# A change to a kernel

A Trainium2 kernel in Tile. Each change is traced through the code before it is run; then its result is given, and at the end why.

## The inputs

From the reference program:

~~~python
D_MODEL = 2048
BATCH = 1
SEQ = 256
DEPTH = 1
CHUNK = 64
HEAD_DIM = 128
MIX_WIDTH = D_MODEL
N_HEADS_FOX = MIX_WIDTH // (2 * HEAD_DIM)
N_HEADS_SB = MIX_WIDTH // (2 * HEAD_DIM)
WIDTH_FOX = N_HEADS_FOX * HEAD_DIM
WIDTH_SB = N_HEADS_SB * HEAD_DIM
IN_COLS = 3 * WIDTH_FOX + N_HEADS_FOX + 3 * WIDTH_SB
D_FF = ((8 * D_MODEL // 3 + 255) // 256) * 256
CONV_WIDTH = 3
Q_BLOCK = 128
EPS = 1e-6
kernel_name = "fox_stickbreak_hybrid_convffn"
_drawn_inputs = setup_inputs
def setup_inputs(seed: int = 0) -> dict:
    key = jax.random.key(seed)
    ks = jax.random.split(key, 14)
    nrm = jax.random.normal
    f32 = jnp.float32
    return {
        "x": nrm(ks[0], (BATCH, SEQ, D_MODEL), f32),
        "attn_norm": 1.0 + 0.02 * nrm(ks[1], (DEPTH, D_MODEL), f32),
        "w_in": nrm(ks[2], (DEPTH, D_MODEL, IN_COLS), f32) * D_MODEL ** -0.5,
        "b_forget": 3.0 + 0.5 * nrm(ks[3], (DEPTH, N_HEADS_FOX), f32),
        "q_norm": 1.0 + 0.02 * nrm(ks[4], (DEPTH, HEAD_DIM), f32),
        "k_norm": 1.0 + 0.02 * nrm(ks[5], (DEPTH, HEAD_DIM), f32),
        "out_norm_fox": 1.0 + 0.02 * nrm(ks[6], (DEPTH, WIDTH_FOX), f32),
        "out_norm_sb": 1.0 + 0.02 * nrm(ks[7], (DEPTH, WIDTH_SB), f32),
        "w_out": nrm(ks[8], (DEPTH, MIX_WIDTH, D_MODEL), f32) * MIX_WIDTH ** -0.5,
        "ffn_norm": 1.0 + 0.02 * nrm(ks[9], (DEPTH, D_MODEL), f32),
        "w_up": nrm(ks[10], (DEPTH, D_MODEL, 2 * D_FF), f32) * D_MODEL ** -0.5,
        "conv_w": nrm(ks[11], (DEPTH, CONV_WIDTH, 2 * D_FF), f32) * CONV_WIDTH ** -0.5,
        "conv_b": 0.02 * nrm(ks[12], (DEPTH, 2 * D_FF), f32),
        "w_down": nrm(ks[13], (DEPTH, D_FF, D_MODEL), f32) * D_FF ** -0.5,
    }
def setup_inputs(seed=0):
    import zlib
    import numpy as np
    out = dict(_drawn_inputs(seed))
    spreads = {}
    factors = {'q_norm': 6.291,
     'k_norm': 5.396,
     'out_norm_fox': 5.074,
     'out_norm_sb': 5.313,
     'ffn_norm': 4.844,
     'conv_b': 5.169}
    for name, (base, spread) in spreads.items():
        noise = np.random.default_rng([zlib.crc32(name.encode()), seed]).standard_normal(out[name].shape)
        drawn = base * np.exp(spread * noise) if base else spread * noise
        out[name] = __import__('jax').numpy.asarray(drawn.astype(out[name].dtype))
    for name, factor in factors.items():
        out[name] = (out[name] * factor).astype(out[name].dtype)
    return out
~~~

## The kernel

This version passes the check below. Parts that the changes do not touch are left out, as marked.

~~~python
from collections import deque
from contextlib import ExitStack
import concourse.bass as bass
import concourse.tile as tile
from concourse import mybir
from concourse._compat import with_exitstack
F32 = mybir.dt.float32
F32R = mybir.dt.float32r
AF = mybir.ActivationFunctionType
ALU = mybir.AluOpType
AX = mybir.AxisListType
P = 128
D = 2048
S = 256
NT = S // P
KT = D // P
HD = 128
NH = 8
WF = NH * HD
IN_COLS = 6 * WF + NH
DFF = 5632
NFT = DFF // P
EPS = 1e-6
BIG = -1.0e30
QSCALE = HD ** -0.5
C_ID, C_TRI, C_ONE = (P * i for i in range(3))
C_ROW = 3 * P
R_A, R_B, R_C, R_01, R_2, R_3, R_H = 0, 1, 2, 3, 4, 5, 6
C_MF = C_ROW + R_H + NH
C_MS, C_NTRI, C_NONE = (C_MF + P * i for i in range(1, 4))
C_COLS = C_MF + 4 * P
LOAD, SUM, SPLIT = 6, 4, 2
STAGGER = 3
FFN_PARTS = [(max(f, 0), f + 8) for f in range(-4, NFT - 4, 8)]
# ... lines 35 to 54 left out
):
# ... lines 56 to 59 left out
    of = out.rearrange("b s d -> (b s) d")
# ... lines 61 to 66 left out
    const = ctx.enter_context(tc.tile_pool(name="const", bufs=1))
    small = ctx.enter_context(tc.tile_pool(name="small", bufs=2))
    big = ctx.enter_context(tc.tile_pool(name="big", bufs=1))
    wraw = ctx.enter_context(tc.tile_pool(name="wraw", bufs=5))
    whi = ctx.enter_context(tc.tile_pool(name="whi", bufs=3))
    wlo = ctx.enter_context(tc.tile_pool(name="wlo", bufs=3))
    psb = ctx.enter_context(tc.tile_pool(name="psb", bufs=4, space=bass.MemoryType.PSUM))
    psu_ctx = ExitStack()
    psu = psu_ctx.enter_context(tc.tile_pool(name="psu", bufs=1, space=bass.MemoryType.PSUM))
    psa = None
    def f32(t):
        return t.bitcast(F32)
    NC2 = 2 * NFT
    cs = const.tile([P, C_MF], F32, name="cs")
    prow = const.tile([50, P], F32, name="prow")
    bf = const.tile([P, NH], F32, name="bf")
    pcol = const.tile([P, 50], F32, name="pcol")
    ga = const.tile([P, KT], F32, name="ga")
    gq = const.tile([P, 1], F32, name="gq")
    junk = const.tile([P, 512], F32, name="junk")
    ccol = const.tile([P, 4, NC2], F32, name="ccol")
    R2 = const.tile([P, S], F32, name="R2")
    rstd1 = const.tile([P, NT], F32, name="rstd1")
    nrstd1 = const.tile([P, NT], F32, name="nrstd1")
    hT = big.tile([P, KT, 2, S], F32R, name="hT")
    xp = xf.rearrange("(t p) d -> p t d", p=P)
    def region(name):
        c = ExitStack()
        return c, c.enter_context(tc.tile_pool(name=name, bufs=1, side="right"))
    x_ctx, x_pool = region("xa")
    x2 = x_pool.tile([P, NT, D], F32, name="xa")
    def load_x(k, n, queue=nc.sync):
        queue.dma_start(x2[:, :, k * P : (k + n) * P], xp[:, :, k * P : (k + n) * P])
    ident = cs[:, C_ID : C_ID + P]
    tri = cs[:, C_TRI : C_TRI + P]
    tri_one = cs[:, C_TRI : C_TRI + 2 * P]
    ones = cs[:, C_ONE : C_ONE + P]
    g_ffn = pcol[:, KT : 2 * KT]
    g_fox, g_sb = pcol[:, 2 * KT : 2 * KT + NH], pcol[:, 2 * KT + NH : 2 * KT + 2 * NH]
    g_q, g_k = pcol[:, 48:49], pcol[:, 49:50]
    def row(i):
        return cs[:, C_ROW + i : C_ROW + i + 1]
    actx = ExitStack()
    late = actx.enter_context(tc.tile_pool(name="late", bufs=1))
    at = actx.enter_context(tc.tile_pool(name="at", bufs=1))
    tmp = actx.enter_context(tc.tile_pool(name="tmp", bufs=2))
    def rows_tile(name):
        return late.tile([P, 512], F32, name=name, tag="rows", bufs=8)
    masks = rows_tile("masks")
    def load_parameters():
        r0 = KT
        for src, n in (
            (ffn_norm, KT), (out_norm_fox, NH), (out_norm_sb, NH), (q_norm, 1), (k_norm, 1)
        ):
            nc.sync.dma_start(prow[r0 : r0 + n, :], src[0].rearrange("(n p) -> n p", p=P))
            r0 += n
        nc.sync.dma_start(cs[:, P:], cst[:, P:C_MF])
        nc.sync.dma_start(masks, cst[:, C_MF:])
        nc.sync.dma_start(bf, b_forget.to_broadcast([P, NH]))
    def rsqrt(out_, ss, scale, n):
        a = small.tile([P, n], F32, name="rs_a", tag=f"rs_a{n}")
        y = small.tile([P, n], F32, name="rs_y", tag=f"rs_y{n}")
        u = small.tile([P, n], F32, name="rs_u", tag=f"rs_u{n}")
        dve.tensor_scalar(a, ss, scale, EPS, op0=ALU.mult, op1=ALU.add)
        yield
        yield
        act.activation(y, a, AF.Ln)
        act.activation(y, y, AF.Exp, scale=-0.5)
        dve.tensor_tensor(u, a, y, op=ALU.mult)
        dve.tensor_tensor(u, u, y, op=ALU.mult)
        dve.tensor_scalar(u, u, -0.5, 1.5, op0=ALU.mult, op1=ALU.add)
        dve.tensor_tensor(out_, y, u, op=ALU.mult)
    def columns(dst, rows, n):
        pp = psb.tile([P, 512], F32, name="pp", tag="t")
        nc.tensor.transpose(pp[:, :n], rows, ident[:n, :n])
        dve.tensor_copy(dst, pp[:, :n])
    def transposed(k):
        ps = psb.tile([P, 2, S], F32, name="ps_x", tag="t")
        for j in range(2):
            for t in range(NT):
                nc.tensor.transpose(
                    ps[:, j, t * P : (t + 1) * P], x2[:, t, (k + j) * P : (k + j + 1) * P], ident
                )
        return ps
    def split_tokens(ps, k, g):
        for j in range(2):
            i = k + j
            act.activation(hT[:, i, 0, :], ps[:, j, :], AF.Identity, scale=g[:, i : i + 1])
            dve.scalar_tensor_tensor(
                hT[:, i, 1, :], ps[:, j, :], g[:, i : i + 1], f32(hT[:, i, 0, :]),
                op0=ALU.mult, op1=ALU.subtract,
            )
    def squares(ss, c):
        for t in range(NT):
            act.activation(
                junk, x2[:, t, c * 512 : (c + 1) * 512], AF.Square, accum_out=ss[:, t, c : c + 1]
            )
    def token_factors(rstd, ss):
        ssum = small.tile([P, NT], F32, name="ssum", tag="ssum")
        dve.tensor_reduce(ssum, ss, axis=AX.X, op=ALU.add)
        yield from rsqrt(rstd, ssum, 1.0 / D, NT)
    steps, following, after, waiting, running, others = [], [], [], deque(), [], []
    hooks = {}
    ticks = [0, -STAGGER]
    turn = [0]
    def new_step(load, sums, prepare, matmuls, follow=None):
        steps.append((load, sums, prepare, matmuls, follow))
    def advance(tasks):
        tasks[:] = [g for g in tasks if next(g, g) is not g]
    def tick():
        ticks[0] += 1
        if waiting and ticks[0] - ticks[1] >= STAGGER:
            running.append(waiting.popleft())
            ticks[1] = ticks[0]
        advance(running)
        advance(others)
    def acc_tile(name):
        nonlocal psa
        if psa is None:
            psu_ctx.close()
            psa = ctx.enter_context(
                tc.tile_pool(name="psa", bufs=1, space=bass.MemoryType.PSUM, reuse_waits="tile")
            )
        turn[0] ^= 1
        return psa.tile([P, 2, 512], F32, name=name, tag=f"acc{turn[0]}")
    def bank_tile(name, slot):
        return psu.tile([P, 512], F32, name=name, tag=f"bank{slot}")
    def load(src):
        raw = wraw.tile([P, 2048], F32, name="w_raw", tag="w_raw")
        a, b = src.shape[1:]
        nc.sync.dma_start(raw[:, : a * b].rearrange("p (a b) -> p a b", a=a), src)
        return raw
    def split(raw, a, b):
        hi = whi.tile([P, 2048], F32R, name="w_hi", tag="w_hi")
        lo = wlo.tile([P, 2048], F32R, name="w_lo", tag="w_lo")
        n = a * b
        act.copy(hi[:, :n], raw[:, :n])
        dve.tensor_tensor(lo[:, :n], raw[:, :n], f32(hi[:, :n]), op=ALU.subtract)
        return (
            hi[:, :n].rearrange("p (a b) -> p a b", a=a),
            lo[:, :n].rearrange("p (a b) -> p a b", a=a),
        )
    def rows_of(w, k0, n, c0, cols):
        return w[k0 * P : (k0 + n) * P, c0 : c0 + cols].rearrange("(k p) c -> p k c", p=P)
    def in_three(accs, parts, n, lhs, starts, stops, cut=None, middle=None):
        hi, lo = parts
        order = [(i, l, hi) for i in range(n) for l in range(2)] + [(i, 0, lo) for i in range(n)]
        for j, (i, l, r) in enumerate(order):
            if middle and 2 * j == len(order):
                middle()
            for t, o in enumerate(accs):
                nc.tensor.matmul(
                    o, lhs(i, l, t), r[:, i, :] if cut is None else r[:, i, cut], start=starts and j == 0,
                    stop=stops and j == 3 * n - 1, skip_group_check=len(accs) == 1 and not starts,
                )
    def middle():
        tick()
    def of_half(h, part, t):
        return h[:, part, t * P : (t + 1) * P]
    def of_tokens(k0):
        return lambda i, part, t: of_half(hT[:, k0 + i], part, t)
    def pieces(w, k0, n, c0, cols, matmuls, follow=None):
        mem = {}
        def loads():
            mem["raw"] = load(rows_of(w, k0, n, c0, cols))
        def prepare():
            mem["parts"] = split(mem["raw"], n, cols)
        new_step(loads, None, prepare, lambda: matmuls(mem["parts"]), follow)
    V0 = 2 * WF
    B0 = 3 * WF + NH
    VC = 344
    oFox = late.tile([P, NH, S], F32, name="oFox")
    oSb = []
    ssq = [late.tile([P, S], F32, name=f"ssq{i}") for i in range(2)]
    identR = at.tile([P, P], F32R, name="identR")
    masksR = at.tile([P, 4 * P], F32R, name="masksR")
    maskS, ntri = masksR[:, P : 2 * P], masksR[:, 2 * P :]
    mask2 = f32(masksR[:, :P]).unsqueeze(1).to_broadcast([P, 2, P])
    lf = at.tile([P, 2, NT, NH], F32, name="lf")[:, 0]
    chi = at.tile([P, S], F32R, name="chi")
    cL = at.tile([P, S], F32R, name="cL")
    cR = at.tile([P, S], F32, name="cR")
    ss1 = const.tile([P, NT, 4], F32, name="ss1")
    ss2 = const.tile([P, NT, 4], F32, name="ss2")
    def heads_tile(name):
        return at.tile([P, 4, S], F32, name=name, tag="qk", bufs=2)
    def open_outputs():
        if not oSb:
            o = at.tile([P, 4, 2, S], F32R, name="oSb", tag="v")
            oSb.extend(o[:, i] for i in range(4))
            oSb.extend(hT[:, KT - 4 + i] for i in range(4))
    started = {"fox": 0, "sb": 0}
    tile_of = {}
    def opening():
        banks = []
        x_loads = {0: [(2, 2), (4, 2)], 1: [(6, 2)], 2: [(8, 4)], 3: [(12, 4)]}
        mem = {}
        def piece(i):
            def loads():
                if i == 0:
                    load_x(0, 2)
                    nc.sync.dma_start(cs[:, :P], cst[:, :P])
                    nc.sync.dma_start(prow[:KT, :], attn_norm[0].rearrange("(n p) -> n p", p=P))
                mem["raw", i] = load(rows_of(wi, 2 * i, 2, V0, 2 * VC))
                for k, n in x_loads.get(i, ()):
                    load_x(k, n)
                if i == 6:
                    load_parameters()
            def tokens():
                ps = transposed(2 * i)
                if i == 0:
                    columns(ga, prow[:KT, :], KT)
                split_tokens(ps, 2 * i, ga)
                mem["parts", i] = split(mem["raw", i], 2, 2 * VC)
                if i % 2:
                    squares(ss1, i // 2)
            def matmuls():
                if i == 0:
                    banks.extend([bank_tile(f"acc_v{t}", 2 * j + t) for t in range(NT)] for j in range(2))
                for j in range(2):
                    in_three(
                        [banks[j][t][:, :VC] for t in range(NT)], mem["parts", i], 2, of_tokens(2 * i),
                        i == 0, i == 7, cut=slice(j * VC, (j + 1) * VC),
                    )
                if i + 2 < 8:
                    tokens_of[i + 2]()
            tokens_of.append(tokens)
            def follow():
                v = tile_of["v"] = at.tile([P, NT, WF], F32, name="vA", tag="v")
                for j in range(2):
                    for t in range(NT):
                        act.activation(
                            v[:, t, j * VC : (j + 1) * VC], banks[j][t][:, :VC], AF.Identity,
                            scale=rstd1[:, t : t + 1],
                        )
                    yield
            new_step(loads, None, tokens if i < 2 else None, matmuls, follow if i == 7 else None)
        tokens_of = []
        for i in range(8):
            piece(i)
    opening()
    def last_values():
        cell = []
        n_v = WF - 2 * VC
        def piece(kq):
            def matmuls(parts):
                if kq == 0:
                    cell.extend(psb.tile([P, 512], F32, name="acc_v", tag="t") for _ in range(NT))
                in_three([o[:, :VC] for o in cell], parts, 4, of_tokens(4 * kq), kq == 0, kq == 3)
            def follow():
                v = tile_of["v"]
                for t in range(NT):
                    act.activation(
                        v[:, t, 2 * VC :], cell[t][:, :n_v], AF.Identity, scale=rstd1[:, t : t + 1]
                    )
                    dve.scalar_tensor_tensor(
                        lf[:, t, :], cell[t][:, n_v:VC], rstd1[:, t : t + 1], bf, op0=ALU.mult, op1=ALU.add
                    )
                others.append(gates())
                yield
            pieces(wi, 4 * kq, 4, V0 + 2 * VC, VC, matmuls, follow if kq == 3 else None)
        for kq in range(4):
            piece(kq)
    def gates():
        yield
        la = tmp.tile([P, NT, NH], F32, name="la", tag="la", bufs=1)
        act.activation(la, lf, AF.Abs)
        act.activation(la, la, AF.Exp, scale=-1.0)
        act.activation(la, la, AF.Ln, bias=1.0)
        dve.scalar_tensor_tensor(lf, lf, 0.0, la, op0=ALU.min, op1=ALU.subtract)
        lrep = tmp.tile([P, NT, 16, NH], F32, name="lrep", tag="t1")
        for t in range(NT):
            dve.tensor_copy(lrep[:, t], lf[:, t, :].unsqueeze(1).to_broadcast([P, 16, NH]))
        yield
        yield
        pc = psb.tile([P, 512], F32, name="pc", tag="t")
        l0 = lrep[:, 0].rearrange("p a b -> p (a b)")
        l1 = lrep[:, 1].rearrange("p a b -> p (a b)")
        nc.tensor.matmul(pc[:, :S], l0, tri_one, start=True, stop=False)
        nc.tensor.matmul(pc[:, P:S], l1, tri, start=False, stop=True)
        yield
        act.copy(chi, pc[:, :S])
        clo = tmp.tile([P, S], F32, name="clo", tag="t1")
        dve.tensor_tensor(clo, pc[:, :S], f32(chi), op=ALU.subtract)
        ct = tmp.tile([P, S], F32, name="ct", tag="t1")
        dve.tensor_scalar(ct, clo, row(R_B), row(R_C), op0=ALU.mult, op1=ALU.add)
        dve.scalar_tensor_tensor(cL, f32(chi), row(R_A), ct, op0=ALU.mult, op1=ALU.add)
        dve.tensor_scalar(ct, clo, row(R_3), row(R_01), op0=ALU.mult, op1=ALU.add)
        dve.scalar_tensor_tensor(cR, f32(chi), row(R_2), ct, op0=ALU.mult, op1=ALU.add)
    last_values()
    T5, S2, S4, T7 = (0, 1), (1, 1), (1, 0), (0, 0)
    sums_cell = []
    def token_sums():
        yield
        raw = wraw.tile([P, 2048], F32, name="h_sum", tag="w_raw")
        h = raw.rearrange("p (k s) -> p k s", k=8)
        dve.tensor_tensor(h, f32(hT[:, :8, 0, :]), f32(hT[:, :8, 1, :]), op=ALU.add)
        yield
        a11, a21, a12, a22 = h[:, :4, :P], h[:, :4, P:], h[:, 4:, :P], h[:, 4:, P:]
        dve.tensor_tensor(a11, a11, a21, op=ALU.subtract)
        dve.tensor_tensor(a21, a21, a22, op=ALU.subtract)
        yield
        dve.scalar_tensor_tensor(a22, a11, -1.0, a22, op0=ALU.mult, op1=ALU.subtract)
        dve.tensor_tensor(a12, a12, a22, op=ALU.add)
        yield
        x_ctx.close()
        ctx_s, pool = region("sums")
        s = pool.tile([P, 2, 2, 4, S], F32R, name="sums")
        sums_cell.extend((ctx_s, s))
        s2 = s.rearrange("p l n i s -> p l (n i s)")
        act.copy(s2[:, 0], raw)
        yield
        dve.tensor_tensor(s2[:, 1], raw, f32(s2[:, 0]), op=ALU.subtract)
    def of_sums(q):
        n, t = q
        return lambda i, p, _: sums_cell[1][:, p, n, i, t * P : (t + 1) * P]
    def of_raw(kb, t):
        return lambda i, p, _: of_half(hT[:, 4 * kb + i], p, t)
    def unit(c_first, c_second, dst, done):
        cols = (c_first, c_second)
        w11, w12, w21, w22 = (rows_of(wi, 4 * h, 4, cols[n], 512) for h in range(2) for n in range(2))
        mem, bank = {}, {}
        slots = dict(zip("acbe", (0, 1, 2, 3) if turn[0] else (2, 3, 0, 1)))
        turn[0] ^= 1
        def r(t, negative=False):
            return (nrstd1 if negative else rstd1)[:, t : t + 1]
        def product(name, new, lhs, weights, load_=(), sums=None, plus=None, follow=None):
            parts = []
            def loads():
                for key, src in load_:
                    mem[key] = load(src)
                if plus is not None:
                    nc.gpsimd.dma_start(
                        mem[weights].rearrange("p (a b) -> p a b", a=4), plus, accum_op=ALU.add
                    )
            def prepare():
                parts.extend(split(mem[weights], 4, 512))
            def matmuls():
                if new:
                    bank[name] = bank_tile(f"bank_{name}", slots[name])
                in_three([bank[name]], parts, 4, lhs, new, True)
            new_step(loads, sums, prepare, matmuls, follow)
        def plain(n, kq, order, follow=None):
            def matmuls(parts):
                for m, (t, name) in enumerate(order):
                    if m:
                        middle()
                    if name not in bank:
                        bank[name] = bank_tile(f"bank_{name}", slots[name])
                    in_three(
                        [bank[name]], parts, 4, lambda i, p, _: of_half(hT[:, 8 + 4 * kq + i], p, t),
                        name == "e" and kq == 0, True,
                    )
            pieces(wi, 8 + 4 * kq, 4, cols[n], 512, matmuls, follow)
        def sum_of(other):
            return lambda: dve.tensor_tensor(mem["11"], mem["11"], mem[other], op=ALU.add) and None
        out = {}
        def evict(name, n, t, negative=False):
            def follow():
                if not out:
                    out.update(dst())
                act.activation(out[n, t], bank[name], AF.Identity, scale=r(t, negative))
                yield
            return follow
        def add(name, n, t, negative=False):
            dve.scalar_tensor_tensor(
                out[n, t], bank[name], r(t, negative), out[n, t], op0=ALU.mult, op1=ALU.add
            )
        def then_add(*what):
            def follow():
                yield
                for w in what:
                    add(*w)
            return follow
        def finish():
            act.activation(out[0, 1], bank["a"], AF.Identity, scale=r(1))
            yield
            add("c", 0, 0)
            others.append(done(out))
        product("a", True, of_raw(0, 0), "11", [("11", w11)], follow=evict("a", 0, 0))
        product("c", True, of_raw(1, 0), "21", [("21", w21)])
# ... lines 448 to 456 left out
    def plain_unit(c_first, c_second, dst, done):
        cols, out, bank = (c_first, c_second), {}, {}
        slots = (0, 1, 2, 3) if turn[0] else (2, 3, 0, 1)
        def piece(n, kq):
            def matmuls(parts):
                if kq == 0:
                    for t in range(NT):
                        bank[n, t] = bank_tile(f"bank_p{t}", slots[2 * n + t])
                in_three(
                    [bank[n, t] for t in range(NT)], parts, 4, of_tokens(4 * kq), kq == 0, kq == 3,
                    middle=middle,
                )
            def follow():
                if not out:
                    out.update(dst())
                for t in range(NT):
                    act.activation(out[n, t], bank[n, t], AF.Identity, scale=rstd1[:, t : t + 1])
                    yield
                if n == 1:
                    others.append(done(out))
            pieces(wi, 4 * kq, 4, cols[n], 512, matmuls, follow if kq == 3 else None)
        for n in range(2):
            for kq in range(4):
                piece(n, kq)
    def row_tiles(name):
        def make():
            return {(n, t): rows_tile(f"{name}{n}{t}") for n in range(2) for t in range(NT)}
        return make
    def to_heads(rows, keys, scales):
        for n in (1, 0):
            dst = tile_of[keys[n]] = heads_tile(keys[n])
            pss = []
            for t in range(NT):
                ps = psb.tile([P, 4, P], F32, name="ps_h", tag="t")
                for h in range(4):
                    nc.tensor.transpose(ps[:, h, :], rows[n, t][:, h * HD : (h + 1) * HD], ident)
                pss.append(ps)
            yield
            for t in range(NT):
                act.activation(dst[:, :, t * P : (t + 1) * P], pss[t], AF.Identity, scale=scales[n])
    def fox_rows(half):
        def done(rows):
            order = [(1, 0), (1, 1), (0, 1), (0, 0)]
            ss = small.tile([P, 4, 4], F32, name="ss", tag="ss")
            rn = small.tile([P, 4, 4], F32, name="rn", tag="rn")
            for m, nt in enumerate(order):
                for h in range(4):
                    act.activation(
                        junk[:, :HD], rows[nt][:, h * HD : (h + 1) * HD], AF.Square,
                        accum_out=ss[:, m, h : h + 1],
                    )
                if m % 2:
                    yield
            flat = "p a b -> p (a b)"
            yield from rsqrt(rn.rearrange(flat), ss.rearrange(flat), 1.0 / HD, 16)
            for m, nt in enumerate(order):
                r3 = rows[nt].rearrange("p (h d) -> p h d", h=4)
                dve.tensor_tensor(r3, r3, rn[:, m, :].unsqueeze(2).to_broadcast([P, 4, HD]), op=ALU.mult)
                if m % 2:
                    yield
            while started["fox"] < 4 * half:
                yield
            yield from to_heads(rows, (f"qA{half}", f"kA{half}"), (gq, g_k))
            for h in range(4 * half, 4 * half + 4):
                waiting.append(fox_head(h, half))
        return done
    def sb_rows(half):
        def done(rows):
            while started["fox"] < NH or started["sb"] < 4 * half:
                yield
            yield from to_heads(rows, (f"qB{half}", f"kB{half}"), (QSCALE, 1.0))
            ready.add(f"qB{half}")
            if "vB" in ready:
                start_sb(half)
        return done
    ready = set()
    def start_sb(half):
        for h in range(4 * half, 4 * half + 4):
            waiting.append(sb_head(h, half))
    def value_rows():
        tile_of["vB"] = row_tiles("vB")()
        return tile_of["vB"]
    def values_done(rows):
        ready.add("vB")
        for half in range(2):
            if f"qB{half}" in ready:
                start_sb(half)
        yield
    def squared(po, group, h):
        if h == 0:
            act.activation(ssq[group], po, AF.Square)
        else:
            sq = tmp.tile([P, S], F32, name="osq", tag="t1")
            act.activation(sq, po, AF.Square)
            return sq
    def fox_head(h, half):
        q, k = tile_of[f"qA{half}"][:, h % 4, :], tile_of[f"kA{half}"][:, h % 4, :]
        v = tile_of["v"]
        cRh = tmp.tile([P, 2, 3 * P], F32R, name="cRh", tag="sps")[:, 0, :S]
# ... lines 556 to 558 left out
        ps = psb.tile([P, 512], F32, name="ps_s", tag="t")[:, : 3 * P].rearrange("p (a b) -> p a b", a=3)
# ... lines 560 to 567 left out
        nm = small.tile([P, NT], F32, name="nm", tag="nm", bufs=4)
# ... lines 569 to 572 left out
        l = small.tile([P, NT], F32, name="l", tag="l", bufs=4)
        pr = tmp.tile([P, 3, P], F32, name="pr", tag="pr")
# ... lines 575 to 577 left out
        rl = small.tile([P, NT], F32, name="rl", tag="rl", bufs=4)
# ... lines 579 to 583 left out
        pt = psb.tile([P, 512], F32, name="ps_p", tag="t")[:, : 3 * P].rearrange("p (a b) -> p a b", a=3)
# ... lines 585 to 587 left out
        pT = tmp.tile([P, 3, P], F32, name="pT", tag="pT")
        act.copy(pT, pt)
        yield
        po = psb.tile([P, S], F32, name="ps_o", tag="t")
# ... lines 592 to 594 left out
        yield
        act.activation(oFox[:, h, :], po, AF.Identity, scale=g_fox[:, h : h + 1])
        sq = squared(po, 0, h)
        if sq is not None:
            dve.tensor_tensor(ssq[0], ssq[0], sq, op=ALU.add)
    def sb_head(h, half):
        q, k = tile_of[f"qB{half}"][:, h % 4, :], tile_of[f"kB{half}"][:, h % 4, :]
        v = [tile_of["vB"][half, t] for t in range(NT)]
        ps = psb.tile([P, 512], F32, name="ps_z", tag="t")[:, : 3 * P].rearrange("p (a b) -> p a b", a=3)
        z0, z1 = ps[:, 0:2, :].rearrange("p a b -> p (a b)"), ps[:, 2, :]
        zz = ps.rearrange("p a b -> p (a b)")
        mm = nc.tensor.matmul
        mm(z0, k[:, :P], q, start=True, stop=False)
        mm(z1, k[:, P:], q[:, P:], start=False, stop=False)
        mm(ps[:, 0, :], identR, maskS, start=False, stop=False)
        mm(z1, identR, maskS, start=False, stop=True)
        started["sb"] += 1
        yield
        e = tmp.tile([P, 3 * P], F32, name="e", tag="pr")
        act.activation(e, zz, AF.Abs)
        act.activation(e, e, AF.Exp, scale=-1.0)
        act.activation(e, e, AF.Ln, bias=1.0)
        dve.scalar_tensor_tensor(e, zz, 0.0, e, op0=ALU.max, op1=ALU.add)
        yield
        yield
        sps = tmp.tile([P, 2, 3 * P], F32R, name="sps", tag="sps")
        act.copy(sps[:, 0, :], e)
        dve.tensor_tensor(sps[:, 1, :], e, f32(sps[:, 0, :]), op=ALU.subtract)
        yield
        yield
        for i in range(2):
            s = sps[:, i, :]
            mm(z0, ntri[:, :P], s[:, : 2 * P], start=False, stop=False, skip_group_check=True)
            mm(ps[:, 1, :], ntri[:, P:], s[:, 2 * P :], start=False, stop=False, skip_group_check=True)
            mm(z1, ntri[:, :P], s[:, 2 * P :], start=False, stop=i == 1, skip_group_check=True)
        yield
        w = tmp.tile([P, 3, P], F32, name="w", tag="pT")
        act.activation(w, ps, AF.Exp)
        yield
        po = psb.tile([P, S], F32, name="ps_o", tag="t")
        hs = slice((h % 4) * HD, (h % 4 + 1) * HD)
        mm(po, v[0][:, hs], w[:, 0:2, :].rearrange("p a b -> p (a b)"), start=True, stop=False)
        mm(po[:, P:], v[1][:, hs], w[:, 2, :], start=False, stop=True)
        yield
        open_outputs()
        o = oSb[h]
        act.activation(o[:, 0, :], po, AF.Identity, scale=g_sb[:, h : h + 1])
        sq = squared(po, 1, h)
        dve.scalar_tensor_tensor(
            o[:, 1, :], po, g_sb[:, h : h + 1], f32(o[:, 0, :]), op0=ALU.mult, op1=ALU.subtract
        )
        if sq is not None:
            dve.tensor_tensor(ssq[1], ssq[1], sq, op=ALU.add)
    unit(0, WF, row_tiles("rA"), fox_rows(0))
    plain_unit(512, WF + 512, row_tiles("rB"), fox_rows(1))
    unit(B0, B0 + WF, row_tiles("rC"), sb_rows(0))
    unit(B0 + 2 * WF, B0 + 2 * WF + 512, value_rows, values_done)
    D_UNIT = len(steps)
    unit(B0 + 512, B0 + WF + 512, row_tiles("rD"), sb_rows(1))
    W_OUT = len(steps)
    def split_fox(h):
        act.copy(hT[:, h : h + 4, 0, :], oFox[:, h : h + 4, :])
        yield
        dve.tensor_tensor(
            hT[:, h : h + 4, 1, :], oFox[:, h : h + 4, :], f32(hT[:, h : h + 4, 0, :]), op=ALU.subtract
        )
    def norm_of_heads(group, rg):
        pg = psb.tile([P, NT], F32, name="pg", tag="t")
        for t in range(NT):
            nc.tensor.matmul(
                pg[:, t : t + 1], ssq[group][:, t * P : (t + 1) * P], ones[:, 0:1],
                start=t == 0, stop=t == NT - 1,
            )
        yield
        yield from rsqrt(rg, pg, 1.0 / WF, NT)
        ready.add(f"rg{group}")
    rgs = [const.tile([P, NT], F32, name=f"rg{i}") for i in range(2)]
    rstd2 = const.tile([P, NT], F32, name="rstd2")
    def next_rows(c):
        pairs = [(k, transposed(k)) for k in (4 * c, 4 * c + 2)]
        following.append(rows_split(pairs))
        yield
    def rows_split(pairs):
        for k, ps in pairs:
            split_tokens(ps, k, g_ffn)
            yield
    cells = {}
    def out_rows(group, c, kh):
        def matmuls(parts):
            if kh == 0:
                cells[c] = acc_tile("acc_o")
            if group == 1 and kh == 1:
                while waiting or running:
                    tick()
            heads = [hT[:, 4 * kh + i] for i in range(4)] if group == 0 else oSb[4 * kh : 4 * kh + 4]
            in_three(
                [cells[c][:, t, :] for t in range(NT)], parts, 4,
                lambda i, p, t: of_half(heads[i], p, t), kh == 0, kh == 1, middle=middle,
            )
            if kh == group and c == 0:
                following.append(norm_of_heads(group, rgs[group]))
        def follow():
            acc = cells[c]
            while f"rg{group}" not in ready:
                yield
            for t in range(NT):
                xs = x2[:, t, c * 512 : (c + 1) * 512]
                dve.scalar_tensor_tensor(
                    xs, acc[:, t, :], rgs[group][:, t : t + 1], xs, op0=ALU.mult, op1=ALU.add
                )
            if group == 1:
                after.append(next_rows(c))
                yield
                squares(ss2, c)
                if c == 3:
                    for _ in token_factors(rstd2, ss2):
                        pass
                    for t in range(NT):
                        dg2.append(small.tile([P, P], F32, name="dg", tag="dg"))
                        dve.tensor_scalar(dg2[t], ident, rstd2[:, t : t + 1], None, op0=ALU.mult)
        pieces(wo, group * NH + 4 * kh, 4, 512 * c, 512, matmuls, follow if kh else None)
    dg2 = []
    for c in range(4):
        for kh in range(2):
# ... lines 719 to 721 left out
    FFN = len(steps)
    ff = fu = crow = None
    up, tokens = [], []
    def open_feed_forward():
        nonlocal ff, fu, crow
        actx.close()
        ff = ctx.enter_context(tc.tile_pool(name="ff", bufs=2))
        fu = ctx.enter_context(tc.tile_pool(name="fu", bufs=1))
        crow = ff.tile([NC2, 4, P], F32, name="crow", tag="val", bufs=1)
        nc.sync.dma_start(crow[:, :3, :], conv_w[0].rearrange("w (n p) -> n w p", p=P))
        nc.sync.dma_start(crow[:, 3, :], conv_b[0].rearrange("(n p) -> n p", p=P))
        up.extend(fu.tile([P, 2, 2 + S], F32, name=f"up{i}") for i in range(2))
        for u in up:
            dve.memset(u[:, :, 0:2], 0.0)
    def parameters():
        pr = psb.tile([P, S], F32, name="pr", tag="t")
        for t in range(NT):
            nc.tensor.matmul(pr[:, t * P : (t + 1) * P], ones, dg2[t], start=t == 0, stop=t == NT - 1)
        dve.tensor_copy(R2, pr)
        tokens.append(R2)
        pc = psb.tile([P, 4, NC2], F32, name="pcc", tag="t")
        for i in range(4):
            nc.tensor.transpose(pc[:, i, :], crow[:, i, :], ident[:NC2, :NC2])
        dve.tensor_copy(ccol, pc)
    class Part:
        def __init__(self, f_lo, f_hi):
            self.f_lo, self.f_hi = f_lo, f_hi
            self.pairs, self.gates, self.sums = [], [], []
    def convolved(ps, f0, tag, bufs):
        u = up[f0 // 2 % 2 ^ (f0 >= NFT)]
        yield
        t2 = ff.tile([P, 2, S], F32, name="t2", tag="t2")
        act.copy(t2, ps[:, :, S:])
        dve.tensor_tensor(t2, ps[:, :, :S], t2, op=ALU.add)
        R = tokens[0].unsqueeze(1).to_broadcast([P, 2, S])
# ... lines 757 to 759 left out
        a = ff.tile([P, 2, S], F32, name=tag, tag=tag, bufs=bufs)
        taps = [ff.tile([P, 2, S], F32, name="tap", tag="t2") for _ in range(2)]
        for j in range(2):
            f = f0 + j
            act.activation(
                a[:, j, :], u[:, j, 2:], AF.Identity,
                scale=ccol[:, 2, f : f + 1], bias=ccol[:, 3, f : f + 1],
            )
        for w in range(2):
            for j in range(2):
                f = f0 + j
                act.activation(
                    taps[w][:, j, :], u[:, j, w : w + S], AF.Copy, scale=ccol[:, w, f : f + 1]
                )
        yield
# ... lines 775 to 777 left out
    def gate_follows(part, ps, f0):
        a = yield from convolved(ps, f0, "gate", 4)
        yield
        act.activation(a, a, AF.Silu)
        part.gates.append(a)
    def val_follows(part, ps, f0):
        a = yield from convolved(ps, NFT + f0, "val", 1)
        gate = part.gates[(f0 - part.f_lo) // 2]
        dve.tensor_tensor(gate, gate, a, op=ALU.mult)
        yield
        g2 = ff.tile([P, 2, 2, S], F32R, name="g2", tag="g2", bufs=7)
        act.copy(g2[:, 0], gate)
        yield
        dve.tensor_tensor(g2[:, 1], gate, f32(g2[:, 0]), op=ALU.subtract)
        part.pairs.append(g2)
        if f0 == part.f_hi - 2 and len(part.pairs) == 4:
            both = [(part.gates[n], part.gates[n + 2]) for n in range(2)]
# ... lines 795 to 802 left out
            for gs in both:
                s = ff.tile([P, 2, 2, 2, S], F32R, name="s", tag="s")
                for i, g in enumerate(gs):
                    act.copy(s[:, 0, i], g)
                part.sums.append(s)
            yield
            for s, gs in zip(part.sums, both):
                for i, g in enumerate(gs):
                    dve.tensor_tensor(s[:, 1, i], g, f32(s[:, 0, i]), op=ALU.subtract)
    def up_pieces(part, f0, follows):
        c0 = f0 * P + (DFF if follows is val_follows else 0)
        cell = []
        def piece(kh):
            mem = {}
            def loads():
                mem["raw"] = load(rows_of(wu, 8 * kh, 8, c0, 2 * P))
            def prepare():
                mem["parts"] = split(mem["raw"], 8, 2 * P)
            def matmuls():
                if kh == 0:
                    cell.append(acc_tile("pu"))
                acc, (hi, lo) = cell[0], mem["parts"]
                for i in range(8):
                    k = 8 * kh + i
                    for j in range(2):
                        nc.tensor.matmul(
                            acc[:, j, :], hi[:, i, j * P : (j + 1) * P],
                            hT[:, k].rearrange("p a b -> p (a b)"), start=k == 0, stop=False,
                        )
                    for j in range(2):
                        nc.tensor.matmul(
                            acc[:, j, S:], lo[:, i, j * P : (j + 1) * P], hT[:, k, 0, :],
                            start=False, stop=k == KT - 1,
                        )
            new_step(loads, None, prepare, matmuls, (lambda: follows(part, cell[0], f0)) if kh else None)
        piece(0)
        yield
        piece(1)
        yield
    def added(c, ps, t, op=ALU.add, final=False):
        xs = x2[:, t, c : c + 512]
        dve.tensor_tensor(xs, xs, ps, op=op)
        if final:
            nc.sync.dma_start(of[t * P : (t + 1) * P, c : c + 512], xs)
        yield
    def down_in_seven(part, c0):
# ... lines 849 to 852 left out
        def of_pairs(h, t):
            return lambda i, p, _: part.pairs[2 * h + i // 2][:, p, i % 2, t * P : (t + 1) * P]
        def of_part_sums(q):
            n, t = q
            return lambda i, p, _: part.sums[i // 2][:, p, n, i % 2, t * P : (t + 1) * P]
        def product(bank, new, lhs, weights, to, op=ALU.add, load_=None, sums=None, plus=None):
            t, h = to
            def loads():
                for name, src in load_ or ():
                    mem[name] = load(src)
                if plus is not None:
                    nc.gpsimd.dma_start(
                        mem[weights].rearrange("p (a b) -> p a b", a=4), plus, accum_op=ALU.add
                    )
            def prepare():
                mem["parts", bank, to] = split(mem[weights], 4, 512)
            def matmuls():
                if new:
                                        mem[bank] = psb.tile([P, 512], F32, name=bank, tag="t")
                in_three([mem[bank]], mem["parts", bank, to], 4, lhs(), new, True)
            new_step(
                loads, sums, prepare, matmuls, lambda: added(c0 + 512 * h, mem[bank], t, op)
            )
        def sum_of(a, b, into):
            def sums():
                dve.tensor_tensor(mem[into], mem[a], mem[b], op=ALU.add)
            return sums
        product("bank_a", True, lambda: of_pairs(0, 0), "11", (0, 0), load_=[("11", w11)])
        yield
        product("bank_c", True, lambda: of_pairs(1, 0), "21", (0, 0), load_=[("21", w21)])
        yield
        product("bank_b", True, lambda: of_part_sums(T5), "11", (1, 1), load_=[("12", w12)], sums=sum_of("11", "12", "11"))
        yield
        product("bank_a", False, lambda: of_part_sums(S2), "11", (0, 1), ALU.subtract, [("22", w22)], sum_of("11", "22", "11"))
        yield
        product("bank_a", False, lambda: of_part_sums(T7), "12", (1, 1), ALU.subtract, plus=w22)
        yield
        product("bank_b", False, lambda: of_part_sums(S4), "22", (0, 1))
        yield
        product("bank_a", False, lambda: of_pairs(1, 1), "11", (1, 0), plus=w21)
        yield
    def down_plain(part, c, final=False):
        n = (part.f_hi - part.f_lo) // 4
        cell = []
        def piece(kh):
            mem = {}
            def loads():
                mem["raw"] = load(rows_of(wd, part.f_lo + 4 * kh, 4, c, 512))
            def prepare():
                mem["parts"] = split(mem["raw"], 4, 512)
            def matmuls():
                if kh == 0 and final:
                    acc = acc_tile("acc")
                    cell.extend(acc[:, t, :] for t in range(NT))
                elif kh == 0:
                    cell.extend(psb.tile([P, 512], F32, name="bank_a", tag="t") for _ in range(NT))
                in_three(
                    cell, mem["parts"], 4,
                    lambda i, p, t: of_half(part.pairs[2 * kh + i // 2][:, :, i % 2], p, t),
                    kh == 0, kh == n - 1,
                )
            def follow():
                for t in range(NT):
                    yield from added(c, cell[t], t, final=final)
            new_step(loads, None, prepare, matmuls, follow if kh == n - 1 else None)
        for kh in range(n):
# ... lines 919 to 921 left out
    for f_lo, f_hi in FFN_PARTS:
# ... lines 923 to 936 left out
        for i, piece in enumerate(pieces):
            next(piece)
            if i in at_piece:
                next(behind.popleft())
        last = part
    for c in (0, 1024):
        halves = [down_plain(last, c + i * 512, final=True) for i in range(2)]
        for g in halves + halves:
            next(g)
    def factors1():
        yield from token_factors(rstd1, ss1)
        dve.tensor_scalar(nrstd1, rstd1, -1.0, None, op0=ALU.mult)
    def head_parameters():
        columns(pcol, prow, 50)
        dve.tensor_copy(identR, ident)
        dve.tensor_copy(masksR, masks)
        dve.tensor_scalar(gq, g_q, QSCALE, None, op0=ALU.mult)
    def reload_x():
        nonlocal x2
        sums_cell[0].close()
        x2 = ctx.enter_context(tc.tile_pool(name="xb", bufs=1, side="right")).tile([P, NT, D], F32, name="xb")
        for c in range(4):
            load_x(4 * c, 4, nc.gpsimd)
    hooks[5] = lambda: following.append(factors1())
    hooks[8] = head_parameters
    hooks[6] = lambda: following.append(token_sums())
    hooks[D_UNIT + 7] = reload_x
    hooks[D_UNIT + 8] = lambda: following.append(split_fox(0))
    hooks[D_UNIT + 9] = lambda: following.append(split_fox(4))
    hooks[FFN + 1] = parameters
    for n in range(-LOAD, len(steps) + 8):
        def at_step(ahead, what):
            if 0 <= n + ahead < len(steps) and steps[n + ahead][what]:
                return steps[n + ahead][what]()
        if n == FFN:
            open_feed_forward()
        at_step(LOAD, 0)
        advance(following)
        at_step(SPLIT, 2)
        advance(following)
        at_step(SUM, 1)
        at_step(0, 3)
        advance(after)
        tick()
        if n in hooks:
            hooks[n]()
        if 0 <= n < len(steps) and steps[n][4]:
            following.append(steps[n][4]())
def _constants():
    import numpy as np
# ... lines 987 to 1006 left out
_INS = [
# ... lines 1008 to 1010 left out
_OUTS = [((1, S, D), "float32")]
def kernel(**inputs):
    import numpy as _np
    import concourse.bacc as _bacc
    import concourse.tile as _tile
    from concourse import mybir as _mybir
    from concourse.bass_utils import run_bass_kernel_spmd as _run
    nc = _bacc.Bacc("TRN2", target_bir_lowering=False, num_devices=1)
    given = {name: _np.ascontiguousarray(inputs[name]) for name in _INS}
    given["cst"] = _constants()
    arrays, args = {}, []
    for name, a in given.items():
        arrays[f"in_{name}_dram"] = a
        args.append(nc.dram_tensor(f"in_{name}_dram", a.shape, _mybir.dt.from_np(a.dtype), kind="ExternalInput").ap())
    for i, (shape, dtype) in enumerate(_OUTS):
        dt = _mybir.dt.from_np(_np.dtype(dtype))
        args.append(nc.dram_tensor(f"out_{i}_dram", shape, dt, kind="ExternalOutput").ap())
    with _tile.TileContext(nc) as tc:
        hybrid_layer(tc, *args)
    r = _run(nc, [arrays], core_ids=[0])
    got = tuple(r.results[0][f"out_{i}_dram"] for i in range(len(_OUTS)))
    return got[0]
~~~

## The check

Each version is built for the chip and then run in the instruction-level simulator with its race detector on. The run must end, and the outputs must be finite and agree with the reference within bounds. A version can fail by a data race, a semaphore race, a deadlock, NaN or inf, wrong values, a read of memory that it has not written, or a refusal by the build. The simulator fills memory that was never written with NaN and refuses most reads of bytes that still belong to an earlier tile. Tile gives a tile its slot at its first write; tiles of one tag take their slots in the order in which the code first writes them, while other ready work may be reordered; a deadlock over slots is found when the kernel is built.

## Change 1, to the kernel above

~~~diff
--- before.py
+++ after.py
@@ -123,13 +123,13 @@
         nc.sync.dma_start(cs[:, P:], cst[:, P:C_MF])
         nc.sync.dma_start(masks, cst[:, C_MF:])
         nc.sync.dma_start(bf, b_forget.to_broadcast([P, NH]))
-    def rsqrt(out_, ss, scale, n):
+    def rsqrt(out_, ss, scale, n, gap=2):
         a = small.tile([P, n], F32, name="rs_a", tag=f"rs_a{n}")
         y = small.tile([P, n], F32, name="rs_y", tag=f"rs_y{n}")
         u = small.tile([P, n], F32, name="rs_u", tag=f"rs_u{n}")
         dve.tensor_scalar(a, ss, scale, EPS, op0=ALU.mult, op1=ALU.add)
-        yield
-        yield
+        for _ in range(gap):
+            yield
         act.activation(y, a, AF.Ln)
         act.activation(y, y, AF.Exp, scale=-0.5)
         dve.tensor_tensor(u, a, y, op=ALU.mult)
@@ -166,9 +166,10 @@
         dve.tensor_reduce(ssum, ss, axis=AX.X, op=ALU.add)
         yield from rsqrt(rstd, ssum, 1.0 / D, NT)
     steps, following, after, waiting, running, others = [], [], [], deque(), [], []
+    ready = set()
     hooks = {}
     ticks = [0, -STAGGER]
-    turn = [0]
+    turn = [1]
     def new_step(load, sums, prepare, matmuls, follow=None):
         steps.append((load, sums, prepare, matmuls, follow))
     def advance(tasks):
@@ -259,7 +260,7 @@
     tile_of = {}
     def opening():
         banks = []
-        x_loads = {0: [(2, 2), (4, 2)], 1: [(6, 2)], 2: [(8, 4)], 3: [(12, 4)]}
+        x_loads = {0: [(4, 2)], 1: [(6, 2)], 2: [(8, 4)], 3: [(12, 4)]}
         mem = {}
         def piece(i):
             def loads():
@@ -267,6 +268,7 @@
                     load_x(0, 2)
                     nc.sync.dma_start(cs[:, :P], cst[:, :P])
                     nc.sync.dma_start(prow[:KT, :], attn_norm[0].rearrange("(n p) -> n p", p=P))
+                    load_x(2, 2)
                 mem["raw", i] = load(rows_of(wi, 2 * i, 2, V0, 2 * VC))
                 for k, n in x_loads.get(i, ()):
                     load_x(k, n)
@@ -280,6 +282,8 @@
                 mem["parts", i] = split(mem["raw", i], 2, 2 * VC)
                 if i % 2:
                     squares(ss1, i // 2)
+                if i == 7:
+                    ready.add("x")
             def matmuls():
                 if i == 0:
                     banks.extend([bank_tile(f"acc_v{t}", 2 * j + t) for t in range(NT)] for j in range(2))
@@ -357,7 +361,6 @@
     T5, S2, S4, T7 = (0, 1), (1, 1), (1, 0), (0, 0)
     sums_cell = []
     def token_sums():
-        yield
         raw = wraw.tile([P, 2048], F32, name="h_sum", tag="w_raw")
         h = raw.rearrange("p (k s) -> p k s", k=8)
         dve.tensor_tensor(h, f32(hT[:, :8, 0, :]), f32(hT[:, :8, 1, :]), op=ALU.add)
@@ -368,7 +371,8 @@
         yield
         dve.scalar_tensor_tensor(a22, a11, -1.0, a22, op0=ALU.mult, op1=ALU.subtract)
         dve.tensor_tensor(a12, a12, a22, op=ALU.add)
-        yield
+        while "x" not in ready:
+            yield
         x_ctx.close()
         ctx_s, pool = region("sums")
         s = pool.tile([P, 2, 2, 4, S], F32R, name="sums")
@@ -505,7 +509,7 @@
                         junk[:, :HD], rows[nt][:, h * HD : (h + 1) * HD], AF.Square,
                         accum_out=ss[:, m, h : h + 1],
                     )
-                if m % 2:
+                if m < 3:
                     yield
             flat = "p a b -> p (a b)"
             yield from rsqrt(rn.rearrange(flat), ss.rearrange(flat), 1.0 / HD, 16)
@@ -529,7 +533,6 @@
             if "vB" in ready:
                 start_sb(half)
         return done
-    ready = set()
     def start_sb(half):
         for h in range(4 * half, 4 * half + 4):
             waiting.append(sb_head(h, half))
@@ -666,7 +669,7 @@
                 start=t == 0, stop=t == NT - 1,
             )
         yield
-        yield from rsqrt(rg, pg, 1.0 / WF, NT)
+        yield from rsqrt(rg, pg, 1.0 / WF, NT, 1)
         ready.add(f"rg{group}")
     rgs = [const.tile([P, NT], F32, name=f"rg{i}") for i in range(2)]
     rstd2 = const.tile([P, NT], F32, name="rstd2")
@@ -677,7 +680,8 @@
     def rows_split(pairs):
         for k, ps in pairs:
             split_tokens(ps, k, g_ffn)
-            yield
+            if k < KT - 4:
+                yield
     cells = {}
     def out_rows(group, c, kh):
         def matmuls(parts):
@@ -693,6 +697,7 @@
             )
             if kh == group and c == 0:
                 following.append(norm_of_heads(group, rgs[group]))
+                next(following[-1])
         def follow():
             acc = cells[c]
             while f"rg{group}" not in ready:
@@ -959,7 +964,7 @@
             load_x(4 * c, 4, nc.gpsimd)
     hooks[5] = lambda: following.append(factors1())
     hooks[8] = head_parameters
-    hooks[6] = lambda: following.append(token_sums())
+    hooks[3] = lambda: following.append(token_sums())
     hooks[D_UNIT + 7] = reload_x
     hooks[D_UNIT + 8] = lambda: following.append(split_fox(0))
     hooks[D_UNIT + 9] = lambda: following.append(split_fox(4))
~~~

### Trace

1. The diff, in order.
 - `rsqrt` takes `gap=2` in place of two fixed yields (`small` tags `rs_a/y/u`).
 - `ready = set()` moves up.
 - `turn` starts at 1 (PSUM tags `bank0..3`, `acc0/1`).
 - `load_x(2, 2)` goes ahead of raw 0 on the sync queue.
 - `tokens` of piece 7 adds "x" to `ready`.
 - `token_sums` loses its first yield and waits for "x" before `x_ctx.close()` (`w_raw`, `hT`, the right-hand region).
 - `fox_rows` yields after m = 0, 1, 2.
 - `norm_of_heads` uses gap 1 and is advanced once at its append (`psb`).
 - `rows_split` drops its yields for k = 12 and 14.
 - The `token_sums` hook goes from 6 to 3.

2. `rsqrt`. `range(2)` gives the old two yields to callers that pass nothing. With gap 1 the statement order is the same: `a` is written, then read by Ln. The yield only sets trace position and Tile orders the read after the write. The callee remains a generator. Closed.

3. `ready`. The first adder is now piece 7's `tokens`; the others add "vB", "qB0", "qB1", "rg0" and "rg1". No name collides with "x", and the later assignment is gone, so nothing resets the set.

4. `turn`. The first unit now gets a, c, b, e = banks 0, 1, 2, 3 instead of 2, 3, 0, 1. Opening's `follow` evicts `banks[0]` (bank0, bank1) first, then bank2 and bank3, so the unit's first bank is the one freed first. After the flip, turn is 0: `plain_unit` takes 2, 3, 0, 1, and its printed lines do not flip. The next units see 0, 1, 0, and the last leaves 1. Every alternation is the old one mirrored.
 `acc_tile` then starts at `acc0` instead of `acc1`. Do old banks still have readers traced after `psu_ctx.close()`? If `finish` is the last step's follow (lines 448 to 456 are left out), it runs in the two advances of n = W_OUT: bank a, then `add("c", 0, 0)`. Both precede `at_step(0, 3)`, where the close happens. That order does not depend on `turn`. Which physical banks `acc0` receives changes only what it waits for.

5. `load_x(2, 2)`. The same bytes are written once, by the same queue. `transposed(2)` for piece 1 is traced at n = -1, and the load at n = -6. Tile's dependency covers the read. Closed.

6. `token_sums`, its inputs. Hook 3 appends at the end of n = 3, so the first run is at n = 4, first advance. It reads `hT[:, :8]`, written by `split_tokens` of pieces 0 to 3. Pieces 0 and 1 run at n = -2 and -1; piece i+2 runs in the matmuls of step i, so pieces 2 and 3 run at n = 0 and 1. All eight chunks are written three trips before the read, and nothing overwrites them until much later.

7. `token_sums`, the slot. `w_raw` has bufs 5. At n = 4, load 10 is traced first; raws 0 to 5 have been split (split 5 ran in step 3's matmuls). Raws 6 to 10 hold all five slots when `h_sum` is first written on the Vector engine. Its slot needs raw 6 released, by `split(mem["raw", 6])` in the matmuls of step 4, traced later and itself partly Vector work. Is that a cycle?
 Split 6 needs raw 6 (loaded), and whi and wlo slots freed by step 3's matmuls, traced at n = 3. Those matmuls need only earlier parts. Transposes of piece 6 need x, a `psb` bank and `ident`. Nothing there reads `h_sum`. Tag order asks only that raw 10 be written before `h_sum`, and raw 10 needs raw 5's slot, freed at n = 3. A blocked first write does not hold back other ready work, so split 6 may go ahead on the Vector engine. No cycle.
 The old version had its own blocked write: at n = 8 load 14 found raws 10 to 13 and `h_sum` in place and waited for split 10, traced later, though that wait sat on a DMA queue.

8. After it: raw 11 takes raw 7's slot (split at n = 5), raw 12 takes raw 8's (n = 6), raw 13 raw 9's, raw 14 raw 10's. Then raw 15 needs `h_sum` released, which follows the two writes of `sums`. Those need x released by pieces up to 7, none of which depends on raw 15. No cycle here either.

9. Closing x. At n = 4 the sum and the first subtractions run, at n = 5 first advance a22 and a12, then "x" is absent, and again on the second advance. Step 5's matmuls call `tokens_of[7]`, where `transposed(14)` and `squares(ss1, 3)` come before `ready.add("x")`. At n = 6 first advance, x closes and `s2[:, 0]` is written; second advance writes `s2[:, 1]`. All x loads were traced by n = -3. No later reader of the old `x2` appears before `reload_x` rebinds it. Without the new wait the close would have come at n = 5, before piece 7's transposes; the `while` line prevents that.

10. `factors1` is appended at n = 5, after `token_sums`; its reduce at n = 6 reads `ss1` after piece 7's squares. `rstd1` is traced at n = 7, before opening's follow at n = 8.

11. `fox_rows`. Three yields replace two, and `rsqrt` starts in the tick that writes the last `ss` row; the Vector read waits for it by dependency. Heads start one tick later. Could `split_fox` at D_UNIT+8 then read an unwritten `oFox`? If a unit is seven products and four plain steps, D_UNIT is about 53 and fox half 1's rows finish near n = 31. Some 30 steps plus middle ticks remain, against roughly 35 ticks for row work, four staggered heads and a head's length. One tick fits, though the exact count rests partly on omitted lines. `sb` heads are gated by "vB" and drained by `while waiting or running`.

12. `norm_of_heads`. `next(following[-1])` runs inside matmuls, while `following` is not being iterated. For group 0 it reads `ssq[0]`, whose last add is in the same block as the last `oFox` write, already needed by `split_fox(4)`. For group 1 the call follows the draining loop at kh = 1. `pg` takes one `psb` slot; other holders (`ps_z`, `po`, `ps_h`) release without a later `psb` tile of their own. The body then writes `rg` two advances later, and the group 1 follow polls "rg1".

13. `rows_split`. For c = 3, k = 12 and 14 now run in one advance, at n = FFN+1 before that step's matmuls read `hT` 8 to 15. The last `oSb` read of `hT[:, 12:]` is at FFN-1, so the write after it is ordered. Both pairs were already transposed, so `psb` demand does not rise.

14. Weighing. No data path is left unordered and no name is read before its writer. The riskiest new access is `h_sum` in a full `w_raw` ring at n = 4; it is closed by split 6 depending on nothing of `h_sum`. Second is the earlier reuse of x's bytes, closed by `while "x" not in ready`. A slot deadlock is the remaining doubt. The forecast is that the version passes.

Verdict before the run: it passes the check (chance of passing: 82 in 100).

### Result

The version deadlocked.

~~~text
DeadlockException: Deadlock detected!
Tile h_sum_347 (needed by I-348, InstTensorTensor from kernel.py::366) is waiting for a slot of tag 'w_raw' of pool 'wraw' (bufs=5); all of that tag's slots are held by w_raw_173, w_raw_224, w_raw_265, w_raw_304, w_raw_345.
If the tiles on a line above must be live at the same time, raise bufs= for their tag or give some of them another tag.
  line 1033, in kernel: with _tile.TileContext(nc) as tc:
~~~

## Trying a fix

The message says that I-348, the first `dve.tensor_tensor` into `h_sum`, has no slot of `w_raw` (bufs=5). Names 173, 224, 265, 304 and 345 belong to raws 6 to 10, loaded at n = 0 to 4. `hooks[3]` appends `token_sums`, so its body starts in the first advance of n = 4, behind load 10. Raw 5 was split in step 3's matmuls, but load 10 takes that slot. Raw 6 is released by `tokens_of[6]` in step 4's matmuls, traced later, and its split ends in a Vector subtract. Step 7 of the trace let that subtract pass the blocked Vector write; the run refutes it. The repair must claim a slot whose release is already traced. At the hook itself only raws 6 to 9 are live, so advancing the generator there suffices and keeps the early start.

~~~diff
--- before.py
+++ after.py
@@ -965,5 +965,5 @@
     hooks[5] = lambda: following.append(factors1())
     hooks[8] = head_parameters
-    hooks[3] = lambda: following.append(token_sums())
+    hooks[3] = lambda: following.append(token_sums()) or next(following[-1])
     hooks[D_UNIT + 7] = reload_x
     hooks[D_UNIT + 8] = lambda: following.append(split_fox(0))
~~~

At the end of n = 3 four raws are live, so `h_sum` takes raw 5's slot, and chunks 0 to 7 of `hT` were written by n = 1. Load 10 now waits for split 6, but on the DMA queue, as load 14 did in the passing version; split 6 needs neither load 10 nor a later slot. The `while` still closes x at n = 6. Remaining doubt: a later fault in the earlier `pg` or the mirrored banks, hidden so far. Chance of passing: 82 in 100.

The patched version passed the check.

The run confirms that the slot cycle is gone; no second fault appeared. The patched version was not run on a chip. It cures the fault for the check and undoes nothing: `h_sum` starts even before load 10. Loads 10 to 12 give up some lead, each waiting for a split traced after it. "the run refutes it" is an inference: the message names no subtract. "The repair must claim a slot whose release is already traced" is too strict: the message also offers more bufs or another tag, and load 10 in the patched version itself takes a slot whose release is traced later.

## Why change 1 failed

A first write in a full tag ring needs a release already traced, or one that later work can reach without needing that write's result and, where the engine's order is fixed, as the two runs suggest for the Vector engine here, without passing it on its own engine. Tile's slot given at the first write and the order of the trace, where an engine keeps it, decide this. In the original, `hooks[6]` and the first `yield` put `h_sum` in the second advance of n = 7, after split 9, with raws 10 to 13 held and one slot free.

On a chip. The build stops while the instructions are being ordered, so no program exists and nothing reaches a chip.

The trace in hindsight. Step 7 went wrong. It counted the ring correctly, "Raws 6 to 10 hold all five slots", and found the release traced later and "itself partly Vector work". It then closed the suspicion with "A blocked first write does not hold back other ready work". That other ready work may be reordered was read as a promise that this subtract would be issued ahead of a blocked write on its own engine; no printed line gives that promise.

Its comparison with load 14 in the old version noted the difference without using it: that wait sits on a DMA queue, while split 10 runs on other engines.

The same count at the end of n = 3 would have shown a free slot, one load before the chosen place. Step 14 ranked this very access as the riskiest but repeated the false closing. Step 8 made a slip that decided nothing: it gave raw 13 the slot of raw 9 and left that of `h_sum` to raw 15, but by step 9's own count `h_sum` is last read at n = 6, before load 13 at n = 7, while split 9 is traced after that load.

To carry over. When a change moves a tile's first write, count the held slots of its tag at that point of the trace. If all are held, and the release that it needs is traced later and includes work on the same engine, where that engine's order is fixed (`tc.manual_schedule`), or work that needs that write's result, treat it as a likely slot deadlock and do not rely on reordering.
